# A change to a kernel

A Trainium2 kernel in Tile. Each change is traced through the code before it is run; then its result is given, and at the end why.

## The inputs

From the reference program:

~~~python
D_MODEL = 1024
BATCH = 1
SEQ = 256
DEPTH = 2
GRID_W = 64
CTX_LEN = 256
A_WIDTH = 512
A_GROUPS = 4
A_GROUP_DIM = A_WIDTH // A_GROUPS
A_CHUNK = 128
B_HEADS = 4
B_HEAD_DIM = 64
B_QK = B_HEADS * 2 * B_HEAD_DIM
B_V = B_HEADS * 2 * B_HEAD_DIM
Q_BLOCK = 128
ROPE_BASE = 10000.0
C_HEADS = 4
C_HEAD_DIM = 128
C_WIDTH = C_HEADS * C_HEAD_DIM
C_CONV = 3
GDN_CHUNK = 64
N_BRANCHES = 3
D_FF = 2816
FFN_CONV = 3
EPS = 1e-6
IN_SPLITS = (A_WIDTH, A_WIDTH, B_QK, B_QK, B_V, C_WIDTH, C_WIDTH, C_WIDTH, C_WIDTH,
             2 * C_HEADS, 2 * C_HEADS, N_BRANCHES * D_MODEL)
D_IN = sum(IN_SPLITS)
kernel_name = 'hybrid_gated_branch_diffusion_block'
~~~

The reference program's inputs, by name, type and shape:

~~~text
x: float32 [1, 256, 1024]
c: float32 [1, 1024]
ctx: float32 [1, 256, 1024]
c_ctx: float32 [1024]
w_mod: float32 [2, 1024, 6144]
b_mod: float32 [2, 6144]
norm1_g: float32 [2, 1024]
w_in: float32 [2, 1024, 7696]
sgu_norm_g: float32 [2, 4, 128]
sgu_w: float32 [2, 4, 128, 128]
sgu_b: float32 [2, 4, 128]
w_a_br: float32 [2, 512, 1024]
q_norm_g: float32 [2, 64]
k_norm_g: float32 [2, 64]
lambda_q1: float32 [2, 64]
lambda_k1: float32 [2, 64]
lambda_q2: float32 [2, 64]
lambda_k2: float32 [2, 64]
subln_g: float32 [2, 128]
w_b_br: float32 [2, 512, 1024]
conv_qkv_w: float32 [2, 3, 1536]
a_log: float32 [2, 2, 4]
dt_bias: float32 [2, 2, 4]
gdn_norm_g: float32 [2, 128]
w_c_br: float32 [2, 512, 1024]
w_o: float32 [2, 1024, 1024]
norm2_g: float32 [2, 1024]
w_up: float32 [2, 1024, 5632]
conv_ffn_w: float32 [2, 3, 5632]
w_down: float32 [2, 2816, 1024]
~~~

## The kernel

This version passes the check below. Parts that the changes do not touch are left out, as marked.

~~~python
import itertools
import math
from contextlib import ExitStack
import numpy as np
import concourse.bass as bass
import concourse.tile as tile
from concourse import mybir
F32 = mybir.dt.float32
F32R = mybir.dt.float32r
BF16 = mybir.dt.bfloat16
I32 = mybir.dt.int32
AF = mybir.ActivationFunctionType
# ... lines 13 to 15 left out
L = 2
D = 1024
NT = 512
SEQ = 256
DFF = 2816
# ... lines 21 to 27 stand in the diff
               ("alog", 8), ("dtb", 8), ("qg", 64), ("kg", 64)):
    PO[_n] = (_o, _o + _w)
    _o += _w
NP = _o
NPP = PO["cq"][0]
# ... lines 33 to 41 left out
def shape_constants():
    c = np.zeros((128, NCST), np.float32)
    def put(name, a):
        s, e = CO[name]
        c[:, s:e] = np.asarray(a, np.float32).reshape(128, e - s)
    p = np.arange(128)
    half, r = p // 64, p % 64
    put("ident", np.eye(128))
    put("ones", np.ones((128, 2)))
# ... lines 51 to 54 left out
    f = np.arange(64)
    triS, mE, mA, isf = (np.zeros((128, 2, n)) for n in (64, 64, 64, 4))
    for y in range(2):
        fwd = half == y
        put(f"tri{y}", same & np.where(fwd[:, None], low, up))
        if y == 0:
            put("sbo", same * np.where(fwd, -1.0, 1.0)[:, None])
        triS[:, y] = np.where(fwd[:, None], r[:, None] <= f, r[:, None] >= f)
        mE[:, y] = np.where(np.where(fwd[:, None], f >= r[:, None], f <= r[:, None]), 0.0, NEG)
        mA[:, y] = np.where(f < r[:, None], 0.0, NEG if y == 0 else -NEG)
# ... lines 65 to 70 left out
    put("eye4", np.tile(np.eye(32), (4, 1)))
    put("eye2", np.tile(np.eye(16), (8, 1)))
    nf = 16
    inv = (np.float32(10000.0) ** (-np.arange(nf, dtype=np.float32) / np.float32(nf))).astype(np.float32)
    t = np.arange(SEQ)
    row = (t // 64).astype(np.float32)[:, None] * inv
    col = (t % 64).astype(np.float32)[:, None] * inv
    cs, sn = np.zeros((SEQ, 2, 2, nf), np.float32), np.zeros((SEQ, 2, 2, nf), np.float32)
    for i, a in enumerate((row, col)):
        cs[:, i, 0] = cs[:, i, 1] = np.cos(a)
        sn[:, i, 0], sn[:, i, 1] = -np.sin(a), np.sin(a)
    put("cos", cs.reshape(2, 128, 64).transpose(1, 0, 2))
    put("sin", sn.reshape(2, 128, 64).transpose(1, 0, 2))
    return c
def host_layout(i):
    i = {k: np.asarray(v) for k, v in i.items()}
    f = np.ascontiguousarray
    o = {}
    both = np.concatenate([i["ctx"][0], i["x"][0]], 0)
# ... lines 90 to 96 stand in the diff
        return a.reshape(l, k // 128, 128, m // 128, 128).transpose(0, 3, 2, 1, 4)
    o["wfm"] = f(fm(np.concatenate([w[:, :, 3072:3584], w[:, :, 2560:3072], w[:, :, 3584:4608], w[:, :, 0:512],
                                    w[:, :, 4624:7696]], 2)))
    tm = np.concatenate([w[:, :, 1536:2048], w[:, :, 2048:2560], w[:, :, 1024:1536], w[:, :, 512:1024]], 2)
    o["wtm"] = f(tm.reshape(L, 2, 4, 128, 8, 256).transpose(0, 4, 1, 3, 2, 5))
    o["wba"] = f(w[:, :, 4608:4624].reshape(L, 8, 128, 16).transpose(0, 2, 1, 3))
    br = np.stack([i["w_a_br"], i["w_b_br"], i["w_c_br"]], 1)
    o["wbr"] = f(br.reshape(L, 3, 4, 128, 4, 2, 128).transpose(0, 1, 4, 3, 5, 2, 6))
    o["wo"] = f(fm(i["w_o"]))
    o["wup"] = f(fm(i["w_up"]))
    o["wdn"] = f(i["w_down"].reshape(L, 2, 11, 128, 8, 128).transpose(0, 1, 4, 3, 2, 5))
    o["sguw"] = f(i["sgu_w"].transpose(0, 3, 1, 2))
    o["sgub"] = f(np.broadcast_to(i["sgu_b"].reshape(L, 1, 512), (L, 128, 512)))
    pr = np.zeros((L, 128, NP), np.float32)
# ... lines 111 to 113 left out
    def cols(a):
        return a.reshape(L, -1, 128).transpose(0, 2, 1)
    def rep(a):
        return np.broadcast_to(a.reshape(L, 1, -1), (L, 128, a.reshape(L, -1).shape[1]))
    put("bmod", cols(i["b_mod"]))
    put("n1g", cols(i["norm1_g"]))
    put("n2g", cols(i["norm2_g"]))
    cq = i["conv_qkv_w"]
    put("cq", cols(np.concatenate([cq[:, :, 512:1024], cq[:, :, 0:512], cq[:, :, 1024:]], 2)))
# ... lines 123 to 126 left out
    for name, key in (("alog", "a_log"), ("dtb", "dt_bias")):
        a = i[key]
        sw = a[:, ::-1]
        put(name, np.concatenate([np.broadcast_to(a.reshape(L, 1, 8), (L, 64, 8)),
                                  np.broadcast_to(sw.reshape(L, 1, 8), (L, 64, 8))], 1))
    put("qg", rep(i["q_norm_g"]))
    put("kg", rep(i["k_norm_g"]))
    o["lam"] = f(rep(np.stack([i["lambda_q1"], i["lambda_k1"], i["lambda_q2"], i["lambda_k2"]], 1)))
# ... lines 135 to 137 left out
def steps(it, *counts):
    for n in counts:
        for _ in range(n):
            next(it, None)
        yield
# ... lines 143 to 147 left out
class _Kernel:
    def __init__(self, tc, a, out, es, dbg):
# ... lines 150 to 152 left out
        self.cp = pool("cp", 1)
        self.wp = pool("wp", 2)
        self.hp = pool("hp", 1)
        self.sp = pool("sp", 1)
        self.tp = pool("tp", 3)
# ... lines 158 to 162 left out
    def slot(self, i, name, shape, dt=F32):
        return self.sp.tile(shape, dt, tag=f"S{i}", name=name)
    def tmp(self, name, shape, dt=F32, tag="t2", bufs=None):
        return self.tp.tile(shape, dt, tag=tag, name=name, **({} if bufs is None else {"bufs": bufs}))
    def small(self, name, shape, tag=None, bufs=1):
        return self.cp.tile(shape, F32, tag=tag or name, name=name, bufs=bufs)
    BANKS = {"p": 2, "g": 3, "a": 2, "b": 1}
    def bank(self, tag, name):
        return self.ps.tile([128, 512], F32, tag=tag, name=name, bufs=self.BANKS[tag])
# ... lines 172 to 174 left out
    def P(self, l, name, j=None, n=1):
        s, e = PO[name]
        par = self.part[:, l, :] if e <= NPP else self.par[l]
        off = 0 if e <= NPP else NPP
        if j is None:
            return par[:, s - off:e - off]
        return par[:, s - off + j:s - off + j + n]
    def tt(self, out, a, b, op):
        self.nc.vector.tensor_tensor(out=out, in0=a, in1=b, op=op)
    def mul(self, out, a, b):
        self.tt(out, a, b, ALU.mult)
    def add(self, out, a, b):
        self.tt(out, a, b, ALU.add)
# ... lines 188 to 191 left out
    def stt(self, out, a, s, b, op0, op1):
        self.nc.vector.scalar_tensor_tensor(out=out, in0=a, scalar=s, in1=b, op0=op0, op1=op1)
    def act(self, out, a, f, scale=1.0, bias=0.0, **k):
        self.nc.scalar.activation(out, a, f, bias=bias, scale=scale, **k)
    def mm(self, out, lhsT, rhs, start=True, stop=True, **k):
        self.nc.tensor.matmul(out, lhsT, rhs, start=start, stop=stop, **k)
    def rsqrt(self, out, src, scale, bias, chain):
        nc = self.nc
        shape = list(out.shape)
        v, t = (self.cp.tile(shape, F32, tag="rsq" + n + chain, name="rsq" + n, bufs=1) for n in "vt")
        if bias is None:
            v = src
        elif isinstance(bias, float):
            self.ts(v, src, scale, bias, ALU.mult, ALU.add)
        else:
            self.stt(v, src, scale, bias, ALU.mult, ALU.add)
        self.ts(out.bitcast(I32), v.bitcast(I32), -0.5, float(0x5F3759DF), ALU.mult, ALU.add)
        self.mul(t, out, out)
        self.mul(t, t, v)
        self.stt(t, t, -10 / 3, t, ALU.add, ALU.mult)
        self.stt(out, t, 5.0, out, ALU.add, ALU.mult)
        self.mul(t, out, out)
        self.stt(t, t, -0.5 * 0.375 ** 3, v, ALU.mult, ALU.mult)
        self.stt(out, t, 1.5 * 0.375, out, ALU.add, ALU.mult)
    def split(self, hi, lo, src):
        self.act(hi, src, AF.Copy)
        self.sub(lo, src, hi.bitcast(F32))
    def wload(self, src, n):
        r = self.wp.tile([128, n], F32, tag="wr", name="wr", bufs=3)
        self.nc.sync.dma_start(out=r, in_=src)
        return r
    def wblock(self, src, n, step):
        hi, lo = [], []
        r = self.wload(src, n)
        for s in range(0, n, step):
            m = min(step, n - s)
            h = self.wp.tile([128, m], F32R, tag="wh", name="wh", bufs=4)
            o = self.wp.tile([128, m], F32R, tag="wl", name="wl", bufs=4)
# ... lines 230 to 233 left out
    def mm3(self, ps, wh, wl, xh, xl, first, last):
        self.mm(ps, wh, xh, start=first, stop=False)
        self.mm(ps, wl, xh, start=False, stop=False)
        self.mm(ps, wh, xl, start=False, stop=last)
    def proj_fm(self, src, kt, xh, xl, c0, ps):
        wh, wl = self.wblock(src, kt * 128, 512)
# ... lines 240 to 242 left out
    def first_load(self, srcs, i, j):
        r = self.wp.tile([128, 2, 512], F32, tag="wr", name="wr2", bufs=3)
# ... lines 245 to 247 left out
    def first_w(self, srcs, i, js):
        w = []
        for j in js:
            if j % 2 == 0:
                if (i, j) not in self.ahead:
                    self.first_load(srcs, i, j)
                r = self.ahead.pop((i, j))
            h, o = (self.wp.tile([128, 512], F32R, tag=t, name=t, bufs=4) for t in ("wh", "wl"))
# ... lines 256 to 258 left out
    def proj_first(self, srcs, xh, xl, c0, pss):
        n = NT - c0
        for i in range(2):
            for j0 in range(0, len(srcs), 4):
                js = range(j0, min(j0 + 4, len(srcs)))
                if i == 0 and j0 == 0:
                    next(self.rest, None)
                w = self.first_w(srcs, i, js)
                parts = ([0, 1], [2, 3]) if i == 0 and j0 == 0 else ([0, 1, 2, 3],)
                for ks in parts:
                    if i + j0 + ks[0] > 0:
                        next(self.rest, None)
                    order = [(k, j) for k in ks for j in js]
                    if i == 1:
                        order.sort(key=lambda t: t[1])
                    for k, j in order:
# ... lines 275 to 278 left out
    def run(self):
        nc = self.nc
        self.ahead, self.late, self.alt = {}, [], 0
        xf, N = self.start()
        xsrc = self.a["xT"]
        for l in range(L):
# ... lines 285 to 297 stand in the diff
                    nc.scalar.dma_start(out=xsrc[:, 4 * j:4 * j + 4], in_=xf.t[j])
        for m0, m1 in ((0, 4), (4, 6), (6, 7), (7, 8)):
            nc.sync.dma_start(out=self.out[:, m0:m1], in_=xf.t[m0 // 4][:, m0 % 4:(m1 - 1) % 4 + 1, 256:512])
    def load_par(self, l, eng=None):
        self.par[l] = self.cp.tile([128, NP - NPP], F32, tag="par", name="par")
        (eng or self.nc.scalar).dma_start(out=self.par[l], in_=self.a["par"][:, l, NPP:])
    def start(self):
        nc = self.nc
        cT = self.cp.tile([128, 8, 2], F32, tag="cT", name="cT")
        nc.sync.dma_start(out=cT, in_=self.a["cT"])
        self.cst0 = self.cp.tile([128, NFIRST], F32, tag="cst0", name="cst0")
        nc.sync.dma_start(out=self.cst0, in_=self.a["cst"][:, :NFIRST])
        self.part = self.cp.tile([128, L, NPP], F32, tag="part", name="part")
        nc.sync.dma_start(out=self.part, in_=self.a["par"][:, :, :NPP])
        xf = self.load_x(self.a["xT"], nc.sync, 2)
        self.par = {}
        self.sc = self.cp.tile([128, 8, 32], F32, tag="scond", name="scond")
        nc.vector.memset(self.sc, 0.0)
        self.act(self.sc[:, :, 0:2], cT, AF.Silu)
        self.modv = [self.small(f"modv{l}", [128, 48, 2]) for l in range(L)]
        self.nlam = {}
        self.wm = {}
        order = [(g, h) for gs in ((2, 0), (3, 1)) for h in range(2) for g in gs]
# ... lines 321 to 327 stand in the diff
        self.first = steps(mods, 0, 1)
        mods = steps(mods, 1, 2, 2, 2)
        N = self.norm_begin(0, 0, xf, 0, mods=mods)
        for k in range(8):
            self.norm_add(N, k)
        return xf, N
    def load_rest(self):
        nc = self.nc
        self.load_par(0, nc.sync)
        self.cst = self.cp.tile([128, NKEEP - NFIRST], F32, tag="cst", name="cst")
        nc.sync.dma_start(out=self.cst, in_=self.a["cst"][:, NFIRST:NKEEP])
        mk = self.tmp("mk", [128, 256])
        nc.sync.dma_start(out=mk, in_=self.a["cst"][:, NKEEP:])
        self.identb = self.cp.tile([128, 128], BF16, tag="identb", name="identb")
        nc.vector.tensor_copy(self.identb, self.C("ident"))
        self.maskb = self.cp.tile([128, 2, 128], BF16, tag="maskb", name="maskb")
        nc.vector.tensor_copy(self.maskb.rearrange("p a b -> p (a b)"), mk)
    def load_x(self, src, eng=None, step=4):
        t = [self.slot(4 + j, f"xf{j}", [128, 4, NT]) for j in range(2)]
        for j in range(2):
            for i in range(0, 4, step):
                (eng or self.nc.scalar).dma_start(out=t[j][:, i:i + step], in_=src[:, 4 * j + i:4 * j + i + step])
        return _Two(t)
    def lam(self, l):
        nc = self.nc
        lt = self.tmp("lamt", [128, 256])
        nc.scalar.dma_start(out=lt, in_=self.a["lam"][l])
        v = lt.rearrange("p (a b d) -> p a b d", a=2, b=2)
        pr = self.tmp("lamp", [128, 2, 64])
        s = self.small("lams", [128, 2])
        self.mul(pr, v[:, :, 0], v[:, :, 1])
        nc.vector.tensor_reduce(out=s, in_=pr, axis=AX.X, op=ALU.add)
        self.act(s, s, AF.Exp)
        li = 0.8 - 0.6 * math.exp(-0.3 * l)
# ... lines 362 to 386 stand in the diff
        mv = m4.rearrange("p (j b r) -> p b j r", b=4, r=32)
        pc = self.bank("b", "pmc")
        for b in range(4):
# ... lines 390 to 407 stand in the diff
            self.mod_product(pm[:, :256], self.wm.pop((g, h)))
            self.mod_finish(0, pm[:, :256], 4 * g + 2 * h, 2)
            yield
    def norm_begin(self, l, n, xf, c0, slots=(), mods=None):
        N = dict(l=l, n=n, xf=xf, c0=c0, mods=mods, s=24 * n)
        N["xn"] = _Two([self.slot(i, "xn", [128, 4, NT]) for i in slots]) if slots else xf
        N["a1"] = self.small(f"a1_{l}{n}", [128, 8, 2])
        N["hh"] = self.hp.tile([128, 8, NT], F32R, tag="hh", name="hh")
# ... lines 416 to 426 stand in the diff
    def norm_add(self, N, k):
        x, c0 = N["xf"], N["c0"]
        if k == 0:
            self.act(N["sum"], x[:, k, c0:], AF.Square)
        else:
            sq = self.tmp("sq", [128, NT - c0])
            self.act(sq, x[:, k, c0:], AF.Square)
            self.add(N["sum"], N["sum"], sq)
        if N["mods"] is None:
            for v, cs in self.halves(c0):
                self.nc.vector.tensor_scalar_mul(N["xn"][:, k, cs], x[:, k, cs], N["a1"][:, k, v:v + 1])
    def norm_end(self, N, fill=iter(())):
        c0, mods, hh, hl, xn, a1, s = (N[i] for i in ("c0", "mods", "hh", "hl", "xn", "a1", "s"))
        mv = self.modv[N["l"]]
        nt = (NT - c0) // 128
        halves = self.halves(c0)
        next(fill, None)
        pss = self.bank("b", "pss")
        for t in range(nt):
            self.mm(pss[:, t:t + 1], N["sum"][:, t * 128:t * 128 + 128], self.C("ones")[:, 0:1])
        rs = self.small("rs", [128, 4], bufs=2)
        self.rsqrt(rs[:, :nt], pss[:, :nt], 1.0 / D, EPS, "n")
        next(fill, None)
        pb = self.bank("a", "pb")
        for t in range(nt):
            self.mm(pb[:, 128 * t:128 * t + 128], rs[:, t:t + 1].to_broadcast([128, 128]), self.C("ident"))
        for k in range(8):
            if mods is None:
                self.mul(xn[:, k, c0:], xn[:, k, c0:], pb[:, :NT - c0])
                for v, cs in halves:
                    sh = mv[:, s + k, v:v + 1]
                    self.act(hh[:, k, cs], xn[:, k, cs], AF.Identity, bias=sh)
                    self.stt(hl[:, k, cs], xn[:, k, cs], sh, hh[:, k, cs].bitcast(F32), ALU.add, ALU.subtract)
        def rest():
            for k0 in range(0, 8, 2):
                if k0 < 4:
                    for k in (k0, k0 + 1):
                        self.mul(xn[:, k, c0:], xn[:, k, c0:], pb[:, :NT - c0])
                next(mods)
                self.norm_gain(N, k0, k0 + 2)
                for k in (k0, k0 + 1):
                    for v, cs in halves:
                        sc, sh = a1[:, k, v:v + 1], mv[:, s + k, v:v + 1]
                        if k0 < 4:
                            self.act(hh[:, k, cs], xn[:, k, cs], AF.Identity, scale=sc, bias=sh)
                            self.ts(xn[:, k, cs], xn[:, k, cs], sc, sh, ALU.mult, ALU.add)
                        else:
                            self.stt(xn[:, k, cs], xn[:, k, cs], sc, pb[:, cs], ALU.mult, ALU.mult)
                            self.act(hh[:, k, cs], xn[:, k, cs], AF.Identity, bias=sh)
                            self.stt(hl[:, k, cs], xn[:, k, cs], sh, hh[:, k, cs].bitcast(F32), ALU.add, ALU.subtract)
                    if k0 < 4:
                        self.sub(hl[:, k, c0:], xn[:, k, c0:], hh[:, k, c0:].bitcast(F32))
                yield
# ... lines 480 to 486 stand in the diff
        self.gdn_beta(g)
        with self.tc.high_priority(offset=AHEAD):
# ... lines 489 to 496 stand in the diff
        with self.tc.high_priority(offset=AHEAD):
            o = self.gdn_scan(g, U)
        if l == 0:
            self.lam(l)
        ya = self.sgu()
        z = self.gdn_z()
        if l > 0:
            self.lam(l)
        yb = self.attn_core()
        yacc = self.branch(0, self.parts(ya, "ya", 4, 5), None, False)
        with self.tc.high_priority(offset=AHEAD):
            yc = self.gdn_out(o, z)
        yacc = self.branch(2, self.parts(yc, "yc", 4, 5), yacc, False)
        yh, yl = self.branch(1, self.parts(yb, "yb", 7, 8), yacc, True)
        xf = self.load_x(xsrc)
        N = self.norm_begin(l, 1, xf, c0, (6, 7))
# ... lines 513 to 520 stand in the diff
    def resid(self, l, s, m, xf, p, c0, scale):
# ... lines 522 to 528 stand in the diff
            ps = slice(256 * v - c0, 256 * v - c0 + 256)
            self.stt(xf[:, m, cs], p[:, ps], gt[:, m, v:v + 1], xf[:, m, cs], ALU.mult, ALU.add)
    def parts(self, y, name, s0, s1):
        h = self.slot(s0, name + "h", [128, 4, NT], F32R)
        lo = self.slot(s1, name + "l", [128, 4, NT], F32R)
# ... lines 534 to 536 left out
    def branch(self, i, y, acc, final):
        l, c0 = self.l, self.c0
        yh, yl = y
        n = NT - c0
        if acc is None:
            acc = [self.slot((6, 1)[j], f"yacc{j}", [128, 4, NT]) for j in range(2)]
        if final:
            oh = [self.slot((9, 3)[j], f"yoh{j}", [128, 4, NT], F32R) for j in range(2)]
            ol = [self.slot((2, 10)[j], f"yol{j}", [128, 4, NT], F32R) for j in range(2)]
        wb = None
# ... lines 547 to 552 stand in the diff
                wb = self.wblock(self.a["wbr"][l, i, m // 2], 1024, 512)
            pb = self.bank("p", "pbr")
            for k in range(4):
                s = slice(k * 128, k * 128 + 128)
                self.mm3(pb[:, :n], wb[0][m % 2][:, s], wb[1][m % 2][:, s], yh[:, k, c0:], yl[:, k, c0:], k == 0, k == 3)
            dst = acc[m // 4][:, m % 4, c0:]
            if i == 0:
                self.stt(dst, sg, 1.0, pb[:, :n], ALU.add, ALU.mult)
            else:
                t = self.tmp("bt", [128, n])
                self.stt(t, sg, 1.0, pb[:, :n], ALU.add, ALU.mult)
                self.add(dst, dst, t)
            if final:
                self.split(oh[m // 4][:, m % 4, c0:], ol[m // 4][:, m % 4, c0:], dst)
        return (oh, ol) if final else acc
    def sgu(self):
        nc, l, c0 = self.nc, self.l, self.c0
        gu = self.slot(10, "gu", [128, 4, NT])
# ... lines 571 to 576 stand in the diff
        nc.scalar.dma_start(out=wT, in_=self.a["sguw"][l])
        nc.scalar.dma_start(out=bs, in_=self.a["sgub"][l].rearrange("p (g i) -> p g i", g=4))
        def use(gr, t0, p):
            gv = self.tmp("gv", [128, 2, 2, 128])
            self.act(gv, p.rearrange("p (t g c) -> p t g c", t=2, g=2), AF.Gelu_apprx_tanh)
            sq = self.tmp("gsq", [128, 2, 2, 128])
            self.act(sq, gv, AF.Square)
            ss = self.small("gss", [128, 2, 2], bufs=2)
            nc.vector.tensor_reduce(out=ss, in_=sq, axis=AX.X, op=ALU.add)
            self.rsqrt(ss, ss, 1.0 / 128, EPS, "s")
            self.mul(gv, gv, ss.unsqueeze(3).to_broadcast([128, 2, 2, 128]))
            self.late.append(lambda: mix(gr, t0, gv))
        def mix(gr, t0, gv):
            pm = self.bank("g", "pmix")
            pv = pm.rearrange("p (g t i) -> p g t i", g=2, t=2)
            for t in range(2):
                for g in range(2):
                    self.mm(pv[:, g, t], gv[:, t, g, :], wT[:, 2 * gr + g, :])
            for g in range(2):
                G = 2 * gr + g
                mx = self.tmp("mx", [128, 2, 128])
                self.stt(mx, pv[:, g], self.P(l, "sg", G), bs[:, G].unsqueeze(1).to_broadcast([128, 2, 128]),
                         ALU.mult, ALU.add)
# ... lines 600 to 605 left out
    def proj_tm(self, g, c0, use, ahead=False):
        pairs = range(c0 // 256, 2)
        pt = {i: self.bank("p", f"ptm{i}") for i in pairs}
        for kb in range(2):
            wh, wl = self.wblock(self.a["wtm"][self.l, g, kb].rearrange("p k m -> p (k m)"), 1024, 512)
            for i in pairs:
                for tt in range(2):
                    o = pt[i][:, 256 * tt:256 * tt + 256]
                    xs = slice((2 * i + tt) * 128, (2 * i + tt) * 128 + 128)
                    for kk in range(4):
# ... lines 616 to 618 left out
                        self.mm(o, self.hh[:, k, xs], wh[j][:, ws], start=f, stop=False, skip_group_check=True)
                        self.mm(o, self.hl[:, k, xs], wh[j][:, ws], start=False, stop=False, skip_group_check=True)
                        self.mm(o, self.hh[:, k, xs], wl[j][:, ws], start=False, stop=k == 7, skip_group_check=True)
# ... lines 622 to 627 left out
    def flush(self):
        while self.late:
            self.late.pop(0)()
    def attn_project(self):
        nc, l, c0 = self.nc, self.l, self.c0
        tabs = {}
        for nm in ("q", "k"):
            g = self.P(l, nm + "g")
            ct = self.small(f"ct{nm}", [128, 2, 64])
            st = self.small(f"st{nm}", [128, 2, 64])
            self.mul(ct, self.C("cos").rearrange("p (t d) -> p t d", t=2), g.unsqueeze(1).to_broadcast([128, 2, 64]))
# ... lines 639 to 643 left out
        qT = self.slot(7, "qhT", [128, 4, NT])
        kT = self.slot(8, "akT", [128, 4, NT])
        vB = self.slot(9, "vB", [128, 4, 512])
        self.aq, self.ak, self.av = qT, kT, vB
        self.qscale = self.small("qscale", [128, 4, 8])
        def use_qk(nm, dstT, gr):
            g, ct, st = tabs[nm]
            def use(t0, p):
                p8 = self.tmp("axq", [128, 2, 4, 64], tag="ta", bufs=3)
                self.act(p8, p.rearrange("p (t h d) -> p t h d", t=2, d=64), AF.Copy)
                sq = self.tmp("asq", [128, 2, 4, 64], tag="ta", bufs=3)
                self.act(sq, p8, AF.Square)
                ss = self.small("qkss", [128, 2, 4], bufs=2)
                nc.vector.tensor_reduce(out=ss, in_=sq, axis=AX.X, op=ALU.add)
                rs = self.small("qkrs", [128, 2, 4], bufs=2)
                self.rsqrt(rs, ss, 1.0 / 64, EPS, "q")
                xc = self.tmp("axc", [128, 2, 4, 64], tag="ta", bufs=3)
                if t0 == 0:
                    self.mul(xc, p8, g.unsqueeze(1).unsqueeze(1).to_broadcast([128, 2, 4, 64]))
                else:
                    xs = sq
                    self.mul(xc, p8, ct.unsqueeze(2).to_broadcast([128, 2, 4, 64]))
# ... lines 666 to 668 left out
                    for t in range(2):
                        for b in range(2):
                            self.mul(x5[:, t, :, :, b, :], p5[:, t, :, :, 1 - b, :],
                                     s5[:, t, :, b, :].unsqueeze(1).to_broadcast([128, 4, 2, 16]))
                    self.add(xc, xc, xs)
                if nm == "k":
                    self.mul(xc, xc, rs.unsqueeze(3).to_broadcast([128, 2, 4, 64]))
# ... lines 676 to 686 left out
        def one(w):
            gr = w % 2
            if w < 2:
                self.proj_tm(w, 0, use_qk("k", kT, gr), l == 0)
            elif w < 4:
                self.proj_tm(w, 0, lambda t0, p, gr=gr: self.act(
                    vB[:, t0:t0 + 2, 256 * gr:256 * gr + 256], p.rearrange("p (t c) -> p t c", t=2), AF.Copy))
# ... lines 694 to 699 stand in the diff
        yb = self.slot(2, "yb", [128, 4, NT])
        gain = self.small("subg", [128, 1], bufs=2)
        li = 0.8 - 0.6 * math.exp(-0.3 * l)
        nc.vector.tensor_scalar_mul(gain, self.P(l, "sub"), 1.0 - li)
        for t in range(c0 // 128, 4):
            nk = 256 if t < 2 else 512
            nq = nk // 128
            s0 = self.small("s0", [128, 4], bufs=2)
            ss = self.small("oss", [128, 4], bufs=2)
            on = self.tmp("on", [128, 4, 128], tag="ta", bufs=3)
            for h in range(4):
                pr = self.tp.tile([128, 2, 512], F32, tag="p4", name="pr", bufs=2)
                mx = self.small("mx2", [128, 2], bufs=3)
                sm = self.small("sm2", [128, 2], bufs=3)
                qs = self.qscale[:, t, 2 * h:2 * h + 2]
                pss = []
                for m in range(2):
                    p = self.bank("a", "psc")
                    self.mm(p[:, :nk], self.aq[64 * m:64 * m + 64, h, 128 * t:128 * t + 128],
# ... lines 719 to 721 left out
                self.stt(mx, mx, -1.0, qs, ALU.mult, ALU.mult)
                for m in range(2):
                    self.act(pr[:, m, :nk], pss[m][:, :nk], AF.Exp, scale=qs[:, m:m + 1], bias=mx[:, m:m + 1],
                             accum_out=sm[:, m:m + 1])
                w = self.small("w1", [128, 1], bufs=3)
                nc.vector.reciprocal(w, sm[:, 1:2])
                self.stt(w, w, sm[:, 0:1], self.nlam[l], ALU.mult, ALU.mult)
                nc.vector.tensor_copy(s0[:, h:h + 1], sm[:, 0:1])
                at = pr[:, 1, :nk]
                self.stt(at, pr[:, 1, :nk], w, pr[:, 0, :nk], ALU.mult, ALU.add)
                pT = self.bank("g", "paT")
                for j in range(nq):
                    nc.tensor.transpose(pT[:, 128 * j:128 * j + 128], at[:, 128 * j:128 * j + 128], self.C("ident"))
                aT = self.tmp("aT", [128, nk], tag="ta", bufs=3)
                self.act(aT, pT[:, :nk], AF.Copy)
                po = self.bank("g", "po")
                for j in range(nq):
                    self.mm(po[:, :128], aT[:, 128 * j:128 * j + 128],
                            self.av[:, j, 128 * h:128 * h + 128], start=j == 0, stop=j == nq - 1)
                self.act(on[:, h], po[:, :128], AF.Copy)
                self.act(aT[:, :128], on[:, h], AF.Square, accum_out=ss[:, h:h + 1])
# ... lines 743 to 745 left out
            self.mul(on, on, ss.unsqueeze(2).to_broadcast([128, 4, 128]))
# ... lines 747 to 749 left out
            self.act(yb[:, :, 128 * t:128 * t + 128], pT.rearrange("p (h t) -> p h t", h=4), AF.Copy,
                     scale=gain)
# ... lines 752 to 758 left out
    def to_tiles(self, dst, src, c0, f):
        d = dst[:, c0:].rearrange("p (s c t) -> p s c t", c=4, t=64)
        v = src.rearrange("p (s c t) -> p s c t", c=4, t=64)
        self.act(d[:, :, 0:2], v[:, :, 0:4:3], f)
        self.act(d[:, :, 2:4], v[:, :, 1:3], f)
    def conv3(self, p, l, name, j, nt, dst, c0):
        w = [self.P(l, name, i * nt + j) for i in range(3)]
        n = NT - c0
        self.act(dst, p[:, :n], AF.Copy, scale=w[1])
        d = dst.rearrange("p (s t) -> p s t", t=SEQ)
        q = p[:, :n].rearrange("p (s t) -> p s t", t=SEQ)
        self.stt(d[:, :, 1:], q[:, :, :SEQ - 1], w[0], d[:, :, 1:], ALU.mult, ALU.add)
        self.stt(d[:, :, :SEQ - 1], q[:, :, 1:], w[2], d[:, :, :SEQ - 1], ALU.mult, ALU.add)
    def gdn_conv(self, j, dst, cc, ssp, p=None):
        l = self.l
        if p is None:
            self.alt += 1
            p = self.bank(("pp", "pa")[l][self.alt % 2], "pqkv")
            self.proj_fm(self.a["wfm"][l, j], 8, self.hh, self.hl, cc, p)
            self.flush()
        t = self.tmp("cv", [128, NT - cc])
        self.conv3(p, l, "cq", j, 12, t, cc)
        d = dst[:, j % 4, :]
        self.to_tiles(d, t, cc, AF.Silu)
        if ssp is not None:
            sq = self.tmp("csq", [128, NT])
            self.act(sq[:, cc:], d[:, cc:], AF.Square)
            if self.late:
                self.late.pop(0)()
            self.late.append(lambda: sums(sq))
# ... lines 789 to 818 left out
        g.update(kT=kT, pq=pk[4:])
        return g
    def gdn_qv(self, g):
        l, c0 = self.l, self.c0
# ... lines 823 to 832 left out
        g.update(qT=qT, vT=vT)
# ... lines 834 to 853 left out
        nc, l, c0 = self.nc, self.l, self.c0
# ... lines 855 to 859 left out
        g.update(ktok=ktok, A=A, inT=inT)
# ... lines 861 to 889 left out
        self.mm(pe, self.identb, self.mask(w), start=False, stop=True)
# ... lines 891 to 894 left out
        nc, c0 = self.nc, self.c0
        vtok = self.slot(5, "vtok", [128, 4, 4, 128])
        qT, kT, inT = g["qT"], g["kT"], g["inT"]
        g.update(vtok=vtok)
# ... lines 899 to 912 left out
    def gdn_gates(self, pbt, rk, vk):
        nc, l = self.nc, self.l
        sm = lambda n: self.small("g_" + n, [128, 4, 8])
        src = pbt[:, 0:64].rearrange("p (t b d h) -> p t b d h", t=4, b=2, d=2)
# ... lines 917 to 928 left out
        self.act(e, e, AF.Exp, scale=-1.0)
# ... lines 930 to 981 left out
    def gdn_scan(self, g, U):
        nc, l, c0 = self.nc, self.l, self.c0
        S = self.tp.tile([128, 2, 4, 128], F32, tag="gS", name="gS", bufs=1)
        res = []
        for s in range(2):
            out_s = c0 == 0 or s == 1
            o = {}
            for step in range(4):
                y = step // 2
                P = step if y == 0 else 3 - step
# ... lines 992 to 994 left out
            for P in range(2):
# ... lines 996 to 999 left out
                sc = self.small("gosc", [128, 4], bufs=2)
# ... lines 1001 to 1009 left out
    def gdn_solve(self, g):
        nc, l, A = self.nc, self.l, g["A"]
        X = self.tp.tile([128, 32, 32], F32, tag="t4a", name="sX", bufs=1)
# ... lines 1013 to 1017 left out
        Lm = self.tp.tile([128, 32, 32], F32, tag="t4b", name="sL", bufs=1)
        T = self.tp.tile([128, 1024], F32, tag="t4c", name="sT", bufs=1)
# ... lines 1020 to 1028 left out
        LC = self.tp.tile([128, 32, 32], F32, tag="t4a", name="sLC", bufs=1)
        nc.vector.transpose(LC.rearrange("p i t -> p (i t)"), Lf)
        Lt = self.tp.tile([128, 32, 32], F32, tag="t4c", name="sLt", bufs=1)
        self.act(Lt, Lm.rearrange("p i c -> p c i"), AF.Copy)
        LR = self.tp.tile([128, 32, 32], F32, tag="t4b", name="sLR", bufs=1)
        nc.vector.transpose(LR.rearrange("p i t -> p (i t)"), Lt.rearrange("p c i -> p (c i)"))
        Z = self.tp.tile([128, 32, 32], F32, tag="t4c", name="sZ", bufs=1)
# ... lines 1036 to 1050 left out
        for a in range(2):
            for y in range(2):
                src = LCv if a == y else LRv
# ... lines 1054 to 1059 left out
        for hb in range(2):
            pu = self.bank("g", "pU2")
            for i in range(16):
                th = hb * 16 + i
                y = (th // 4) % 2
                for a in range(2):
# ... lines 1066 to 1068 left out
                    if a == y:
                        self.mm(o, LR[r, :, th], Z[r, th], tile_position=(64 * a, ro))
                    else:
                        self.mm(o, Z[r, th], LR[r, :, th], tile_position=(64 * a, ro))
# ... lines 1073 to 1078 left out
        for t in range(4):
            Ut = U[:, t].rearrange("p y h i -> p (y h) i")
            self.mul(Ut, Ut, g["r1"][:, t].unsqueeze(2).to_broadcast([128, 8, 64]))
        return U
    def gdn_step(self, q, U, S, t, y, first, out_s, o, P):
# ... lines 1084 to 1088 left out
        b128 = lambda n: q[n][:, t, hs].unsqueeze(2).to_broadcast([128, 4, 128])
        rhs = vtok[:, t]
        if not first:
            pk = self.bank("g", "pkS")
            for h in range(4):
                for a in range(2):
                    self.mm(pk[R[a], 128 * h:128 * h + 128], q["kT"][:, h, 128 * t + 64 * a:128 * t + 64 * a + 64], S[:, dirs[a], h, :])
            rhs = self.tmp("rhs", [128, 4, 128], tag="tg", bufs=4)
            for h in range(4):
                self.stt(rhs[:, h], pk[:, 128 * h:128 * h + 128], q["neG"][:, t, 4 * y + h:4 * y + h + 1], vtok[:, t, h],
                         ALU.mult, ALU.add)
        V = self.bank("g", "pV")
        for h in range(4):
            for a in range(2):
                self.mm(V[R[a], 128 * h:128 * h + 128], U[R[a], t, y, h, :], rhs[R[a], h, :])
        V4 = V.rearrange("p (h e) -> p h e", h=4)
        vn = self.tp.tile([128, 2, 4, 128], F32, tag="t4" + "abc"[(2 * t + y) % 3], name="vn", bufs=1)
        self.mul(vn[:, 1], V4, b128("tail"))
        if out_s:
            self.mul(vn[:, 0], V4, b128("r2"))
            if not first:
                pq = self.bank("g", "pq")
                for h in range(4):
                    for a in range(2):
                        ch = t * 128 + 64 * a
                        self.mm(pq[R[a], 128 * h:128 * h + 128], qT[:, h, ch:ch + 64], S[:, dirs[a], h, :])
            po = self.bank("g", "pgo")
            for h in range(4):
                for a in range(2):
                    self.mm(po[R[a], 128 * h:128 * h + 128], inT[R[a], t, y, h, :], vn[R[a], 0, h, :])
            po4 = po.rearrange("p (h e) -> p h e", h=4)
            if P not in o:
                o[P] = self.tp.tile([128, 4, 128], F32, tag="go", name="go", bufs=4)
                if first:
                    nc.vector.tensor_copy(o[P], po4)
                else:
                    self.mul(o[P], pq.rearrange("p (h e) -> p h e", h=4), b128("eG"))
                    self.add(o[P], po4, o[P])
            else:
                tq = self.tmp("tq", [128, 4, 128], tag="tg", bufs=4)
                self.mul(tq, pq.rearrange("p (h e) -> p h e", h=4), b128("eG"))
                self.add(o[P], po4, o[P])
                self.add(o[P], o[P], tq)
        for a in range(2):
            d = dirs[a]
            pS = self.bank("g", "pS")
            for h in range(4):
                self.mm(pS[:, 128 * h:128 * h + 128], ktok[R[a], t, h, :], vn[R[a], 1, h, :])
            if first:
                self.act(S[:, d].rearrange("p h e -> p (h e)"), pS, AF.Copy)
            else:
                for h in range(4):
                    self.stt(S[:, d, h], S[:, d, h], q["gts"][:, a, t, 4 * y + h:4 * y + h + 1],
                             pS[:, 128 * h:128 * h + 128], ALU.mult, ALU.add)
    def gdn_z(self):
        l, c0 = self.l, self.c0
        z = self.slot(3, "z", [128, 4, NT])
# ... lines 1146 to 1151 stand in the diff
    def gdn_out(self, outs, z):
        nc, l = self.nc, self.l
        for t, ot in outs:
            p = self.bank("b", "pgT")
            for h in range(4):
                nc.tensor.transpose(p[:, 128 * h:128 * h + 128], ot[:, h, :], self.C("ident"))
            pv = p.rearrange("p (h a t) -> p h a t", h=4, a=2)
            for h in range(4):
                zc = self.cols(z[:, h, :], t)
# ... lines 1161 to 1167 stand in the diff
            fh, fl = [], []
            for jj in range(11):
                j = hf * 11 + jj
                cv = []
                if j == 0:
                    ms = (0, 22, 1, 23)
                    first = {m: self.bank("pg"[m >= 22], "pup") for m in ms}
                    self.proj_first([self.a["wup"][l, m] for m in ms], hh, hl, c0,
                                    [first[m] for m in ms])
                for m in (j, 22 + j):
                    if m in first:
                        p = first[m]
                    else:
                        p = self.bank("pg"[m >= 22], "pup")
                        self.proj_fm(self.a["wup"][l, m], 8, hh, hl, c0, p)
# ... lines 1183 to 1189 stand in the diff
                    fh.append(self.slot((1, 6, 7)[jj // 4], "fh", [128, 4, NT], F32R))
                    fl.append(self.slot((8, 2, 3)[jj // 4], "fl", [128, 4, NT], F32R))
                self.split(fh[-1][:, jj % 4, :n], fl[-1][:, jj % 4, :n], cv[0])
# ... lines 1193 to 1200 stand in the diff
                                         kn * 128, 512)
                    for k in range(kn):
                        i, s = k // 4, slice(k % 4 * 128, k % 4 * 128 + 128)
                        kk = k0 + k
                        self.mm3(p[:, :n], wh[i][:, s], wl[i][:, s], fh[kk // 4][:, kk % 4, :n], fl[kk // 4][:, kk % 4, :n],
                                 kk == 0, kk == 10)
# ... lines 1207 to 1215 stand in the diff
        self.t = tiles
    def __getitem__(self, key):
        p, k, c = key
        return self.t[k // 4][p, k % 4, c]
def kernel(**inputs):
# ... lines 1221 to 1227 stand in the diff
        aps[n] = nc.dram_tensor(f"in_{n}_dram", v.shape, mybir.dt.from_np(v.dtype), kind="ExternalInput").ap()
    out = nc.dram_tensor("out_0_dram", (128, 8, SEQ), F32, kind="ExternalOutput").ap()
    with tile.TileContext(nc) as tc:
        body(tc, aps, out)
    r = run_bass_kernel_spmd(nc, [arrays], core_ids=[0])
    y = np.asarray(r.results[0]["out_0_dram"])
    return np.ascontiguousarray(y.transpose(2, 1, 0).reshape(1, SEQ, D))
~~~

## The check

Each version is built for the chip and then run in the instruction-level simulator with its race detector on. The run must end, and the outputs must be finite and agree with the reference within bounds. A version can fail by a data race, a semaphore race, a deadlock, NaN or inf, wrong values, a read of memory that it has not written, or a refusal by the build. The simulator fills memory that was never written with NaN and refuses most reads of bytes that still belong to an earlier tile. Tile gives a tile its slot at its first write; tiles of one tag take their slots in the order in which the code first writes them, while other ready work may be reordered; a deadlock over slots is found when the kernel is built.

## Change 1, to the kernel above

~~~diff
--- before.py
+++ after.py
@@ -21,7 +21,6 @@
 EPS = 1e-6
 NEG = -30000.0
 AHEAD = 300000
-FILL = (("p4", "p4"), ("t4a", "t4b"))
 PO = {}
 _o = 0
 for _n, _w in (("bmod", 48), ("n1g", 8), ("n2g", 8), ("cq", 36), ("cf", 132), ("sg", 4), ("sub", 1), ("gn", 1),
@@ -90,7 +89,9 @@
     o["xT"] = f(both.reshape(NT, 8, 128).transpose(2, 1, 0))
     cc = np.stack([i["c_ctx"], i["c"][0]], 0)
     o["cT"] = f(cc.reshape(2, 8, 128).transpose(2, 1, 0))
-    o["wmod"] = f(i["w_mod"].reshape(L, 8, 128, 12, 2, 256).transpose(0, 3, 4, 2, 1, 5))
+    o["wmod"] = f(i["w_mod"][0, :, :2048].reshape(8, 128, 4, 2, 256).transpose(2, 3, 1, 0, 4))
+    o["wmt"] = f(np.concatenate([i["w_mod"][0, :, 2048:], i["w_mod"][1]], 1).T.reshape(80, 128, 1024))
+    o["cB"] = f(np.broadcast_to(np.stack([i["c_ctx"], i["c"][0]], 0)[None], (128, 2, 1024)))
     w = i["w_in"]
     def fm(a):
         l, k, m = a.shape
@@ -285,13 +286,13 @@
             last = l == L - 1
             if l > 0:
                 self.load_par(l)
-            early = self.mod(1, (4, 5, 6), (5,), "g") if last else iter(())
-            hh, hl = self.norm_end(N, steps(early, 2, 3, 2) if last else self.first)
+            hh, hl = self.norm_end(N, iter(()) if last else self.first)
             c0 = 256 if last else 0
-            xf, N = self.mixer(l, hh, hl, xsrc, c0, early)
-            late = self.mod(l, (10, 11), (), "g")
-            hh, hl = self.norm_end(N, steps(late, 2, 3, 1))
-            N = self.ffn(l, hh, hl, xf, c0, itertools.chain(late, self.mod(1, range(4), (9, 10)) if not last else ()))
+            if not last:
+                self.mods = self.mod()
+            xf, N = self.mixer(l, hh, hl, xsrc, c0)
+            hh, hl = self.norm_end(N)
+            N = self.ffn(l, hh, hl, xf, c0)
             if not last:
                 xsrc = self.dp.tile([128, 8, NT], F32, tag="xs", name="xs")
                 for j in range(2):
@@ -321,7 +322,7 @@
         srcs = [self.a["wfm"][0, j] for j in range(6)]
         places = (1, 2, 3, 6, 7, 8, 9, 10)
         for n, loads in enumerate((((0, 0), (0, 2)), ((0, 4),), ((1, 0), (1, 2)), ())):
-            self.mod_ahead(0, order[2 * n:2 * n + 2], places[2 * n:2 * n + 2])
+            self.mod_ahead(order[2 * n:2 * n + 2], places[2 * n:2 * n + 2])
             for i, j in loads:
                 self.first_load(srcs, i, j)
         mods = self.mod_first(order)
@@ -362,25 +363,14 @@
         t = self.nlam[l] = self.small("nlam", [128, 1])
         self.sub(t, s[:, 1:2], s[:, 0:1])
         nc.vector.tensor_scalar_add(t, t, -li)
-    def mod_load(self, l, g, h, where):
-        src = self.a["wmod"][l, g, h]
-        if isinstance(where, int):
-            r = self.slot(where, "wm", [128, 8, 256])
-            self.nc.sync.dma_start(out=r, in_=src)
-            return [r[:, k] for k in range(8)]
-        r = []
-        n = 8 // len(where)
-        for i, tag in enumerate(where):
-            t = self.tp.tile([128, n, 256], F32, tag=tag, name="wm2", bufs={"p4": 2, "tg": 4, "go": 4, "ta": 3}.get(tag, 1))
-            self.nc.sync.dma_start(out=t, in_=src[:, n * i:n * i + n])
-            r += [t[:, k] for k in range(n)]
-        return r
-    def mod_ahead(self, l, which, places):
-        self.wm.update({w: self.mod_load(l, *w, p) for w, p in zip(which, places)})
+    def mod_ahead(self, which, places):
+        for (g, h), i in zip(which, places):
+            self.wm[g, h] = r = self.slot(i, "wm", [128, 8, 256])
+            self.nc.sync.dma_start(out=r, in_=self.a["wmod"][g, h])
     def mod_product(self, pm, r):
         for k in range(8):
             q = k % 4
-            self.mm(pm[32 * q:32 * q + 32, :], self.sc[:, k, :], r[k], start=k < 4, stop=k >= 4)
+            self.mm(pm[32 * q:32 * q + 32, :], self.sc[:, k, :], r[:, k], start=k < 4, stop=k >= 4)
     def mod_finish(self, l, pm, j, n):
         m4 = self.tmp("m4", [128, 128 * n])
         self.nc.vector.transpose(m4, pm)
@@ -390,18 +380,29 @@
             self.mm(pc[32 * b:32 * b + 32, 0:2 * n], self.C("eye4"), mv[:, b, :, 0:2], tile_position=(0, 32 * b))
         self.add(self.modv[l][:, j:j + n, :], pc[:, 0:2 * n].rearrange("p (j v) -> p j v", v=2),
                  self.P(l, "bmod", j, n).unsqueeze(2).to_broadcast([128, n, 2]))
-    def mod(self, l, groups, places, tag="a"):
-        at = itertools.cycle(places)
-        for g in groups:
-            pm = None
-            for h in range(2):
-                r = self.wm.pop((g, h), None) or self.mod_load(l, g, h, next(at))
-                if pm is None:
-                    pm = self.bank(tag, "pmod")
-                self.mod_product(pm[:, 256 * h:256 * h + 256], r)
-                yield
-            self.mod_finish(l, pm, 4 * g, 4)
+    def mod(self):
+        nc = self.nc
+        sb = self.cp.tile([128, 2, 1024], F32, tag="scb", name="scb")
+        nc.sync.dma_start(out=sb, in_=self.a["cB"])
+        self.act(sb, sb, AF.Silu)
+        for n in range(80):
+            l, j = (0, 16 + n) if n < 32 else (1, n - 32)
+            vs = (0, 1) if l == 0 or j < 16 else (1,)
+            w = self.wp.tile([128, 1024], F32, tag="wm", name="wmt", bufs=1)
+            nc.sync.dma_start(out=w, in_=self.a["wmt"][n])
+            if n % 4 == 0:
+                m4 = self.small("m4", [128, 4, 2], bufs=2)
+            for v in vs:
+                o = w if v else self.tmp("mj", [128, 1024], BF16)
+                nc.vector.scalar_tensor_tensor(out=o, in0=w, scalar=1.0, in1=sb[:, v], op0=ALU.mult, op1=ALU.mult,
+                                               accum_out=m4[:, n % 4, v:v + 1])
+            if n % 4 == 3:
+                self.add(self.modv[l][:, j - 3:j + 1, vs[0]:], m4[:, :, vs[0]:],
+                         self.P(l, "bmod", j - 3, 4).unsqueeze(2).to_broadcast([128, 4, len(vs)]))
             yield
+    def more(self, n=1):
+        for _ in range(n):
+            next(self.mods, None)
     def mod_first(self, order):
         for g, h in order:
             pm = self.bank("g", "pmod")
@@ -416,11 +417,12 @@
         N["hl"] = self.hp.tile([128, 8, NT], F32R, tag="hl", name="hl")
         N["sum"] = self.tmp("sqs", [128, NT - c0], tag="go", bufs=4)
         if mods is None:
-            self.norm_gain(N, 0, 8)
+            self.norm_gain(N, 0, 8, c0 // 256)
         return N
-    def norm_gain(self, N, k0, k1):
-        g = self.P(N["l"], "n2g" if N["n"] else "n1g", k0, k1 - k0).unsqueeze(2).to_broadcast([128, k1 - k0, 2])
-        self.stt(N["a1"][:, k0:k1], self.modv[N["l"]][:, N["s"] + 8 + k0:N["s"] + 8 + k1, :], 1.0, g, ALU.add, ALU.mult)
+    def norm_gain(self, N, k0, k1, v=0):
+        g = self.P(N["l"], "n2g" if N["n"] else "n1g", k0, k1 - k0).unsqueeze(2).to_broadcast([128, k1 - k0, 2 - v])
+        self.stt(N["a1"][:, k0:k1, v:], self.modv[N["l"]][:, N["s"] + 8 + k0:N["s"] + 8 + k1, v:], 1.0, g, ALU.add,
+                 ALU.mult)
     @staticmethod
     def halves(c0):
         return [(v, slice(256 * v, 256 * v + 256)) for v in range(c0 // 256, 2)]
@@ -480,7 +482,7 @@
         next(fill, None)
         self.rest = iter(()) if mods is None else rest()
         return hh, hl
-    def mixer(self, l, hh, hl, xsrc, c0, early):
+    def mixer(self, l, hh, hl, xsrc, c0):
         self.l, self.hh, self.hl, self.c0 = l, hh, hl, c0
         g = self.gdn_begin()
         self.gdn_qv(g)
@@ -489,8 +491,6 @@
             self.gdn_keys(g)
         with self.tc.high_priority(offset=AHEAD):
             U = self.gdn_solve(g)
-        for _ in itertools.chain(early, self.mod(l, range(4 + 3 * l, 10), ((5, 7, 8, 9), (5, 7, 8))[l])):
-            pass
         self.attn_project()
         with self.tc.high_priority(offset=AHEAD):
             self.gdn_intra(g)
@@ -513,8 +513,6 @@
         for m in range(8):
             p = self.bank("pg"[m % 2], "pwo")
             self.proj_fm(self.a["wo"][l, m], 8, _Two(yh), _Two(yl), c0, p)
-            if m == 1:
-                self.mod_ahead(l, ((10, 0), (10, 1), (11, 0), (11, 1)), (1, 8) + FILL)
             self.resid(l, 16, m, xf, p, c0, 0.5)
             self.norm_add(N, m)
         return xf, N
@@ -522,7 +520,8 @@
         if self._gt[0] != (l, s):
             gt = self.small("gt", [128, 8, 2], bufs=2)
             self._gt = (l, s), gt
-            self.nc.vector.tensor_scalar_mul(gt, self.modv[l][:, s:s + 8, :], scale)
+            v = c0 // 256
+            self.nc.vector.tensor_scalar_mul(gt[:, :, v:], self.modv[l][:, s:s + 8, v:], scale)
         gt = self._gt[1]
         for v in range(c0 // 256, 2):
             cs = slice(256 * v, 256 * v + 256)
@@ -547,6 +546,8 @@
         for m in range(8):
             pg = self.bank("p", "pg")
             self.proj_fm(self.a["wfm"][l, 20 + 8 * i + m], 8, self.hh, self.hl, c0, pg)
+            if l == 0 and i == 0 or l > 0 and i < 2:
+                self.more()
             sg = self.tmp("sg", [128, n])
             self.act(sg, pg[:, :n], AF.Tanh, scale=0.5)
             if m % 2 == 0:
@@ -571,6 +572,7 @@
         for m in range(4):
             p = self.bank("p", "pu")
             self.proj_fm(self.a["wfm"][l, 16 + m], 8, self.hh, self.hl, c0, p)
+            self.more(l == 0)
             self.act(gu[:, m, c0:], p[:, :NT - c0], AF.Gelu_apprx_tanh)
         wb = self.tp.tile([128, 2, 4, 128], F32, tag="gS", name="sguwb", bufs=1)
         wT, bs = wb[:, 0], wb[:, 1]
@@ -694,6 +696,7 @@
             else:
                 self.proj_tm(w, c0, use_qk("q", qT, gr), l == 0)
         for w in (2, 0, 3, 1, 4, 5):
+            self.more(l == 0)
             one(w)
     def attn_core(self):
         nc, l, c0 = self.nc, self.l, self.c0
@@ -1146,6 +1149,7 @@
         for m in range(4):
             p = self.bank("p", "pj")
             self.proj_fm(self.a["wfm"][l, 12 + m], 8, self.hh, self.hl, c0, p)
+            self.more(l == 0)
             self.flush()
             self.act(z[:, m, c0:], p[:, :NT - c0], AF.Silu)
         return z
@@ -1161,7 +1165,7 @@
                 self.stt(zc, pv[:, h], self.P(l, "gn"), zc, ALU.mult, ALU.mult)
         self.dump(f"yc{l}", z)
         return z
-    def ffn(self, l, hh, hl, xf, c0, mods):
+    def ffn(self, l, hh, hl, xf, c0):
         nc = self.nc
         n = NT - c0
         for hf in range(2):
@@ -1183,7 +1187,8 @@
                     t = self.tmp("fcv", [128, n], tag="ta", bufs=3)
                     self.conv3(p, l, "cf", m, 44, t, c0)
                     cv.append(t)
-                    next(mods, None)
+                if l == 0:
+                    self.more()
                 self.act(cv[0], cv[0], AF.Silu)
                 self.mul(cv[0], cv[0], cv[1])
                 if jj % 4 == 0:
@@ -1193,8 +1198,8 @@
             if hf == 1 and l + 1 < L:
                 N = self.norm_begin(l + 1, 0, xf, 0, (9, 10))
             for m in range(8):
-                if m == 2 and hf == 1 and l + 1 < L:
-                    self.mod_ahead(l + 1, ((4, 0), (4, 1), (5, 0), (5, 1), (6, 0)), FILL + (("t4c", "gS"), ("tg",) * 4, ("go", "go", "go", "ta")))
+                if l == 0:
+                    self.more(1 + hf)
                 p = self.bank("pg"[m % 2], "pdn")
                 for k0, kn in ((0, 8), (8, 3)):
                     wh, wl = self.wblock(self.a["wdn"][l, hf, m][:, k0:k0 + kn].rearrange("p k m -> p (k m)"),
@@ -1207,9 +1212,6 @@
                 self.resid(l, 40, m, xf, p, c0, 1.0)
                 if hf == 1 and l + 1 < L:
                     self.norm_add(N, m)
-            if hf == 0:
-                for _ in mods:
-                    pass
         return N if l + 1 < L else None
 class _Two:
     def __init__(self, tiles):
@@ -1221,7 +1223,7 @@
     import concourse.bacc as bacc
     from concourse.bass_utils import run_bass_kernel_spmd
     lay = host_layout(inputs)
-    nc = bacc.Bacc("TRN2", target_bir_lowering=False, num_devices=1)
+    nc = bacc.Bacc("TRN2", target_bir_lowering=False, num_devices=1, dynamic_dma_scratch_size=1024)
     arrays, aps = {}, {}
     for n, v in lay.items():
         arrays[f"in_{n}_dram"] = v
~~~

### Trace

1. The hunks in order.
- `FILL` is removed.
- Host: `wmod` shrinks to layer 0, columns 0:2048. New are `wmt` [80,128,1024] and `cB` [128,2,1024].
- `run`: the `early` and `late` generators go. `self.mods = self.mod()` is created once, in layer 0, before `mixer`.
- `start`: `mod_ahead` loses its layer argument.
- `mod_load` goes; `mod_ahead` loads into S slots; `mod_product` indexes `r[:, k]`.
- `mod` becomes an 80-step Vector-engine generator with tiles `scb`, `wm`, `mj`, `m4`. `more(n)` advances it.
- `norm_begin`/`norm_gain`: the gain is computed from half `v = c0 // 256` on.
- `mixer`: the drain loop `for _ in itertools.chain(early, self.mod(...))` and a prefetch are removed.
- `resid`: `gt` is restricted to `v:`.
- `more` calls are added in `branch`, `sgu`, `attn_project`, `gdn_z` and `ffn` (two places). The drain of `mods` after `hf == 0` is removed.
- `Bacc` gets `dynamic_dma_scratch_size=1024`.

2. Host layout. `w_mod[0, :, 2048:]` is [1024,4096] and `w_mod[1]` is [1024,6144]. Joined and transposed they are [10240,1024], hence 80 blocks of 128 rows. Block n, partition p, element k holds the weight of output 128n+p for input k. With `l, j = (0, 16 + n) if n < 32 else (1, n - 32)`, block 0 is layer 0 j=16, block 31 is j=47, block 32 is layer 1 j=0, block 79 is j=47. The smaller `wmod` is [4,2,128,8,256], and `order` names only groups 0 to 3. The layout is consistent.

3. Is the new multiply-and-reduce legal? `in0=w` and `in1=sb[:, v]` are both fp32 [128,1024] in SBUF from partition 0, so no two inputs start in different quadrants. The accumulator goes to `m4[:, n % 4, v:v + 1]`, fp32. For v=0 the product goes to bf16 `mj`, which nothing reads; for v=1 it overwrites `w`, after v=0 has read it. Whether a builder check objects to a bf16 product beside an fp32 accumulator is not shown; the sum itself is fp32.

4. Space. New per partition: `scb` 8192 bytes, `wm` 4096, `m4` 2×32. `mj` is 2048 bytes in tag `t2`, whose `csq` [128,512] fp32 tile is already 2048. The Trainium skill's SBUF page names a 16 KiB per-partition DMA scratch carveout. If `dynamic_dma_scratch_size=1024` sets that carveout, it releases 15360 bytes against about 12352 added. Printed DMAs come from sync and scalar, which need no descriptor ring there. The whole total cannot be formed from the printed lines.

5. Do partly written `m4` columns matter? For layer 1, j≥16, `vs=(1,)`, so `m4[:, :, 0]` stays unwritten. The add reads `m4[:, :, vs[0]:]`, which is column 1 alone. Later readers in layer 1 use `c0=256`: `halves` yields v=1, `norm_gain` gets v=1, and `gt` starts at v=1. The first norm of layer 1 needs both halves of j 0..15, and there `vs=(0, 1)`. The half restriction is closed by those slices.

6. Which steps must have run before each read in layer 0? `mod_first` supplies j 0..15. `resid(l, 16, ...)` reads j 16..23, requiring blocks 0..7. `norm_begin(l, 1, xf, c0, (6, 7))` calls `norm_gain(N, 0, 8, 0)`, which reads `modv[0][:, 24+8+0 : 24+8+8]`, that is j 32..39. Those are blocks 16..23. The write is issued only when `n % 4 == 3`, so j 36..39 arrive with block 23, the 24th advance.

7. Count the advances in program order within layer 0's mixer.
- `attn_project`: `for w in (2, 0, 3, 1, 4, 5): self.more(l == 0)` gives 6; `range(True)` is one trip. Blocks 0..5.
- `sgu`: 4 trips, blocks 6..9.
- `gdn_z`: 4 trips, blocks 10..13.
- `branch(0, ...)`: 8 trips under `l == 0 and i == 0`, blocks 14..21.
- `branch(2, ...)` and `branch(1, ...)` with l=0: the condition is false, 0.
- The `wo` loop and `gdn_out` have none.

The total is 22, so the last block is n=21.

8. Could something supply the missing two? `more` is new, so a left-out unchanged line cannot call it; every call site is in the diff. `self.mods` is otherwise untouched. The old drain in `mixer`, running groups 4 to 9 (j 16..39) to the end, is exactly the block removed. Nothing replaces it before `norm_begin`.

9. Follow it. Block 19 closes j 32..35. Blocks 20 and 21 put accumulations into a fresh `m4`, but the add for `j - 3:j + 1` = 36:40 has not been written in the program. `norm_gain` then issues `self.stt(N["a1"][:, k0:k1, v:], self.modv[...][:, 32:40, v:], ...)`. `modv0` has its own tag, one buffer, and bytes of j 36..39 that nobody has written. The write comes only with the second `more` in `ffn`, later in program order, so Tile orders it after this read rather than before it.

10. Effect. `a1[:, 4:8]` takes never-written contents. `norm_add` multiplies `x[:, k, cs]` by `N["a1"][:, k, v:v + 1]` for k=4..7, and the values would spread through `hh`, `hl` and all up projections. This holds on every schedule.

11. Other deadlines. Had the mixer passed, j 24..31 (blocks 8..15) are ready for the norm's shift, and gate j 40..47 (block 31) is needed by `resid(l, 40, ...)`: 22+11 advances plus one at m=0 make 34, enough. Layer 1's first gain needs block 47: 22+11+8+11 = 52, enough. Its mixer gate needs block 55: 68 by the end of the layer. Its second norm needs block 71: 68+16 covers all 80. Only the deadline of step 6 is missed.

12. Weighing. Builder acceptance of the space and of the bf16 product is unseen but shows no fault. The certain fault is the read of `modv[0][:, 36:40]` two advances before its write. It is met at layer 0's second norm, first as a read of never-written memory; NaN would be its consequence. The forecast is failure by that read, with NaN as the next likeliest name for it.

Verdict before the run: it reads memory that it has not written, or goes out of bounds (chance of passing: 4 in 100).

### Result

The version read memory that it had not written, or went out of bounds.

~~~text
RuntimeError: Attempt to read data for sbuf tensor modv0_90 (id: 12) accessed memory that's partially uninitialized
~~~

## Trying a fix

Steps 6 to 9 found this fault: `modv0_90` is `modv[0]`, partially uninitialized because columns 36:40 await block 23 while 22 advances precede `norm_begin`. Two more advances at layer 0's end of branches supply them; every printed later deadline then only gains slack.

~~~diff
--- before.py
+++ after.py
@@ -509,4 +509,5 @@
         yacc = self.branch(2, self.parts(yc, "yc", 4, 5), yacc, False)
         yh, yl = self.branch(1, self.parts(yb, "yb", 7, 8), yacc, True)
+        self.more(2 * (l == 0))
         xf = self.load_x(xsrc)
         N = self.norm_begin(l, 1, xf, c0, (6, 7))
~~~

With 24 advances, blocks 20 to 23 and their add come before the gain reads 32:40. Layer 0 then ends at 70 advances, and the 16 of layer 1's branches exhaust all 80 blocks. No tile or byte is added, and no temporary of the branches is still needed there. What remains is a fault that the first stop hid, such as a wrong sum beside the bf16 product or a race; neither shows in the printed lines. Chance of passing: 87 in 100.

The patched version passed the check.

The pass confirms that two advances before `norm_begin` suffice in the simulator; the patched version was not run on a chip. The patch cures the fault, because the `add` for 36:40 is now issued before the gain reads it. It gives up no part of the change; the two blocks merely stand back to back instead of beside projections. By the count alone, two advances in the `m` loop of `branch(2, ...)` would also meet the deadline.

## Why change 1 failed

The deciding rule comes from the code: blocks n < 32 fill j = 16 + n, and the `add` into `modv` runs only when `n % 4 == 3`, so a group of four columns exists only after its last block. Before the change, the drain loop in `mixer` finished groups 4 to 9 ahead of this norm.

A chip would be harmed as well: by the code, `a1` for k = 4..7 would be formed from stale SBUF bytes and scale half of the second norm (not run).

The trace in hindsight. The forecast was right. Steps 6 and 7 decided it, and both hold on recount; step 8 ruled out a hidden supplier, because every `more` call is in the diff. Step 11's sums also hold for the failing version: 34 of 32 needed, 52 of 48, 68 of 56, and 84 of 72. In the patched version they are 36, 54, 70 and 86.

Steps 3 and 4 left the bf16 product, the accumulator and the unseen space total open. The patched version keeps all of them and passes, so the build and the simulator accept them. Step 10's spread through `hh` and `hl` was not reached, as the run stopped at the read. No second fault was named.

To carry over. When a drain of a generator is replaced by scattered single advances, count the advances before each reader and compare them with the step that actually issues the write, here the last of each group of four.
